# A change to a kernel

A Trainium2 kernel in Tile for eight cores. Each change is traced through the code before it is run; then its result is given, and at the end why.

## The inputs

From the reference program:

~~~python
D_MODEL = 2048
BATCH = 1
SEQ = 512
DEPTH = 1
HEAD_DIM = 128
N_HEADS_A = 8
N_HEADS_B = 8
D_A = N_HEADS_A * HEAD_DIM
D_B = N_HEADS_B * HEAD_DIM
D_MIX = D_A + D_B
Q_RANK = 512
IDX_HEADS = 16
IDX_DIM = 64
TOPK_MAX = 256
N_BUCKETS = 32
MAX_DISTANCE = 128
Q_BLOCK = 128
N_GROUPS = 4
EXPERTS_PER_GROUP = 8
N_EXPERTS = N_GROUPS * EXPERTS_PER_GROUP
EXPERT_TOPK = 2
D_EXPERT = 512
MOE_BLOCK = 128
N_MOD = 6
EPS = 1e-6
IN_COLS = (Q_RANK, HEAD_DIM, HEAD_DIM, IDX_DIM, IDX_HEADS, D_B, D_B, D_B)
D_IN = sum(IN_COLS)
kernel_name = "hymba_dsa_stickbreak_hmoe_layer"
_drawn_inputs = setup_float32
def setup_float32(seed: int = 0) -> dict:
    key = jax.random.key(0)
    ks = jax.random.split(key, 24)
    f = jnp.float32
    nrm = lambda k, shape, s: jax.random.normal(k, shape, f) * s
    L, D = DEPTH, D_MODEL
    return {
        "x": nrm(ks[0], (BATCH, SEQ, D), 1.0),
        "c": nrm(ks[1], (BATCH, D), 1.0),
        "w_mod": nrm(ks[2], (L, D, N_MOD * D), 0.5 * D ** -0.5),
        "b_mod": nrm(ks[3], (L, N_MOD * D), 0.02),
        "ln1_g": 1.0 + nrm(ks[4], (L, D), 0.02),
        "w_in": nrm(ks[5], (L, D, D_IN), D ** -0.5),
        "q_norm_g": 1.0 + nrm(ks[6], (L, Q_RANK), 0.02),
        "w_q_up": nrm(ks[7], (L, Q_RANK, D_A + IDX_HEADS * IDX_DIM), Q_RANK ** -0.5),
        "q_gain": 1.0 + nrm(ks[8], (L, HEAD_DIM), 0.02),
        "k_gain": 1.0 + nrm(ks[9], (L, HEAD_DIM), 0.02),
        "rel_bias": nrm(ks[10], (N_BUCKETS, N_HEADS_A), 0.5),
        "gn_a": 1.0 + nrm(ks[11], (L, D_A), 0.02),
        "gn_b": 1.0 + nrm(ks[12], (L, D_B), 0.02),
        "w_out": nrm(ks[13], (L, D_MIX, D), D_MIX ** -0.5),
        "ln2_g": 1.0 + nrm(ks[14], (L, D), 0.02),
        "router_g": nrm(ks[15], (L, D, N_GROUPS), D ** -0.5),
        "router_e": nrm(ks[16], (L, D, N_EXPERTS), D ** -0.5),
        "w_gate": nrm(ks[17], (L, N_EXPERTS, D, D_EXPERT), D ** -0.5),
        "w_up": nrm(ks[18], (L, N_EXPERTS, D, D_EXPERT), D ** -0.5),
        "w_down": nrm(ks[19], (L, N_EXPERTS, D_EXPERT, D), D_EXPERT ** -0.5),
    }
def setup_float32(seed=0):
    import zlib
    import numpy as np
    out = dict(_drawn_inputs(seed))
    spreads = {}
    factors = {'ln1_g': 4.006,
     'q_norm_g': 4.74,
     'q_gain': 8.0,
     'k_gain': 8.0,
     'gn_a': 8.0,
     'gn_b': 7.873,
     'ln2_g': 4.507}
    for name, (base, spread) in spreads.items():
        noise = np.random.default_rng([zlib.crc32(name.encode()), seed]).standard_normal(out[name].shape)
        drawn = base * np.exp(spread * noise) if base else spread * noise
        out[name] = __import__('jax').numpy.asarray(drawn.astype(out[name].dtype))
    for name, factor in factors.items():
        out[name] = (out[name] * factor).astype(out[name].dtype)
    return out
def setup_inputs():
    return {k: jnp.asarray(v).astype(jnp.bfloat16) for k, v in setup_float32(0).items()}
~~~

## The kernel

This version passes the check below. Parts that the changes do not touch are left out, as marked.

~~~python
import math
from contextlib import ExitStack
import numpy as np
import ml_dtypes
import concourse.bass as bass
from concourse import mybir
F32 = mybir.dt.float32
BF16 = mybir.dt.bfloat16
AF = mybir.ActivationFunctionType
ALU = mybir.AluOpType
AX = mybir.AxisListType
ALL = ("core_a", "core_b", "hbm")
GROUPS = [list(range(8))]
P = 128
NEG = -1.0e30
CAP = 64
# ... lines 17 to 31 left out
def _constants():
# ... lines 33 to 55 left out
    oh = np.zeros((33, 1024), f)
    for j in range(32):
        oh[j] = (bk == j) & (d >= 0)
    oh[32] = np.where(d < 0, NEG, 0.0)
    return f32, b16.astype(ml_dtypes.bfloat16), oh.astype(ml_dtypes.bfloat16)
def kernel(tc, ins, outs):
    nc = tc.nc
    out = outs[0]
    V, A, G, T = nc.vector, nc.scalar, nc.gpsimd, nc.tensor
    pid = nc.partition_id()
    cf, cb, coh = _constants()
    cf_d = nc.inline_tensor(cf, name="cst_f32")
    cb_d = nc.inline_tensor(cb, name="cst_b16")
    coh_d = nc.inline_tensor(coh, name="cst_oh")
    f2_d = nc.dram_tensor("bias_rows", [8, 576], BF16)
    ET = mybir.EngineType
    es = ExitStack()
    with es:
        big = es.enter_context(tc.sbuf_pool(name="big", bufs=6))
        exp_ = es.enter_context(tc.sbuf_pool(name="ex", bufs=2))
        cst = es.enter_context(tc.sbuf_pool(name="cst", bufs=1))
        psum = es.enter_context(tc.psum_pool(name="psum", bufs=8))
        es2 = ExitStack()
        wk = es2.enter_context(tc.sbuf_pool(name="wk", bufs=1))
        es3 = ExitStack()
        es3.enter_context(tc.manual_schedule(engines={ET.PE, ET.Activation, ET.DVE, ET.SP}))
        def bigt(name, shape, dt=BF16):
            return big.tile(shape, dt, name=name, tag="big")
        def ext(name, shape, dt=BF16):
            return exp_.tile(shape, dt, name=name, tag="ex")
        def ps(name="ps"):
            return psum.tile([P, 512], F32, name=name, tag="ps")
        def psb(name="psb"):
            return psum.tile([P, 1024], BF16, name=name, tag="ps")
        def w2(name):
            return wk.tile([P, 512], F32, name=name, tag="w2", bufs=4)
# ... lines 92 to 98 stand in the diff
            tc.add_manual_dep(dma.ins, gate.ins.name, mybir.DependencyInfo(mybir.DependencyClass.Sync, mybir.DependencyReason.DATA), reason="pace the loads")
        def weave(*gens):
            gens = list(gens)
            while gens:
                for g in list(gens):
# ... lines 104 to 157 stand in the diff
        V.memset(oneb[:], 1.0)
        gvec = cst.tile([P, 1], F32, name="gvec")
        V.memset(gvec[:], 1.0)
        def rstd_act(ssq, n, dst):
            A.activation(dst, ssq, AF.Ln, bias=epsb[:dst.shape[0], 0:1], scale=1.0 / n)
            return A.activation(dst, dst, AF.Exp, scale=-0.5)
# ... lines 164 to 173 left out
        def matvec(w, dst, bsl):
            pm = ps("pm")
            for v in range(2):
                for m in range(2):
                    for k in range(16):
                        i = (v * 2 + m) * 2
                        T.matmul(pm[:, i:i + 2], w[:, k, v, m::2], c2[:, k, :], start=(k == 0), stop=(k == 15))
            V.tensor_reduce(dst.rearrange("p v m -> p (v m)"), pm[:, 0:8].rearrange("p (i t) -> p i t", t=2), axis=AX.X, op=ALU.add)
            V.tensor_tensor(dst, dst, bsl, op=ALU.add)
        modo = cst.tile([P, 2, 2], F32, name="modo")
        matvec(wmA, modo[:], bmod[:, 0:2, :])
        modA = cst.tile([P, 8, 4], F32, name="modA")
# ... lines 186 to 191 stand in the diff
        sh = cst.tile([P, 16, 2], BF16, name="sh")
        shv = sh[:].rearrange("p (r m) l -> p r m l", m=2)
        V.tensor_copy(shv[:, :, :, 0], modA[:, :, 0:2])
        V.tensor_tensor(shv[:, :, :, 1], modA[:, :, 0:2], shv[:, :, :, 0], op=ALU.subtract)
        NS = 106
        wsh = wk.tile([P, 16, NS], BF16, name="wsh", tag="wsh")
        pbs = ps("pbs")
        for k in range(16):
            T.matmul(pbs[0:NS, 0:2], wraw[:, k, 0:NS], sh[:, k, :], start=(k == 0), stop=(k == 15))
        for k in range(16):
            A.activation(wsh[:, k, :], wraw[:, k, 0:NS], AF.Copy, scale=A1f[:, k:k + 1])
# ... lines 203 to 232 stand in the diff
        R1 = k2("R1", [P, 512], F32)
        V.tensor_copy(R1[:], pr[:])
        shr = k2("shr", [P, 512], F32)
        V.tensor_tensor(shr[0:NS, :], pps[0:NS, :], R1[0:NS, :], op=ALU.mult)
        V.tensor_scalar(shr[0:NS, :], shr[0:NS, :], bsh[0:NS, 0:1], None, op0=ALU.add)
# ... lines 238 to 240 left out
        gate_e1 = V.scalar_tensor_tensor(shs[0:NS, 1, :], shr[0:NS, :], gvec[0:NS, 0:1], shs[0:NS, 0, :], op0=ALU.mult, op1=ALU.subtract)
# ... lines 242 to 253 left out
        with tc.collective(replica_groups=GROUPS, shared_outs=[cq[:], ki[:], wi[:], ka[:], va[:], sc8[:]], sems=2) as cc:
            s0, s1 = cc.sems
            sh4 = shs[:].rearrange("p l (s t) -> p s l t", s=8)
            inc = 0
            for j in range(4):
                for l in range(2):
                    inc += cc.remote_dma_broadcast_einops(cq[:, j, l], sh4[16 * j:16 * j + 16, :, l], remote_sem=s0, rearrange="R p S t -> S (R p) t")
            for a in range(2):
                inc += cc.remote_dma_broadcast_einops(ki[a * 64:a * 64 + 64], shs[96:104], remote_sem=s0, repeat="R p l f -> S (R p) l f")
            inc += cc.remote_dma_broadcast_einops(wi[:], shr[104:106, :].rearrange("p (s t) -> p s t", s=8), remote_sem=s0, rearrange="R p S t -> S (R p) t")
            inc1 = cc.remote_dma_broadcast_einops(ka[:], shr[64:80, :], remote_sem=s1, repeat="R p f -> S (R p) f")
            inc1 += cc.remote_dma_broadcast_einops(va[:], shs[80:96], remote_sem=s1, repeat="R p l f -> S (R p) l f")
# ... lines 266 to 274 stand in the diff
            for v in range(2):
# ... lines 276 to 320 stand in the diff
        bqk = cst.tile([P, 3], F32, name="bqk")
        ppj = [None] * 3
# ... lines 323 to 334 stand in the diff
            nl = 2 if j < 2 else 1
            for k in ks:
                for l in range(nl):
# ... lines 338 to 348 stand in the diff
                c0 = half * 1024 + (q4 * 4 + c4) * P
                for l in range(2):
                    for j in range(4):
                        T.matmul(pq[:, c4 * 64:(c4 + 1) * 64], wq[:, j, c0:c0 + P], cq[:, j, l, :], start=(j == 0 and l == 0), stop=(j == 3 and l == 1))
            return pq
        qix = wk.tile([P, 2, 8, 64], BF16, name="qix")
        for q4 in range(2):
            pq = qup(1, q4)
            A.copy(qix[:, 0, q4 * 4:q4 * 4 + 4, :].rearrange("p c t -> p (c t)"), pq[:, 0:256])
            sub(pq[:, 0:256], qix[:, 0, q4 * 4:q4 * 4 + 4, :].rearrange("p c t -> p (c t)"), qix[:, 1, q4 * 4:q4 * 4 + 4, :].rearrange("p c t -> p (c t)"))
        pw = ps("pw")
        wi2 = wk.tile([16, 2, 64], F32, name="wi2")
        for a in range(2):
            V.tensor_copy(wi2[:, a, :], wi[:])
        T.matmul(pw[:, 0:16], wi2[:].rearrange("p a t -> p (a t)"), I32[0:16, 0:16], start=True, stop=True)
# ... lines 364 to 370 stand in the diff
        V.tensor_scalar(cmask[:], pcm[:, 0:256], -1.0e29, NEG, op0=ALU.is_lt, op1=ALU.mult)
        acc = cmask
        for cp in range(4):
            for par in range(2):
                px = ps("px")
                pr_ = slice(par * 64, par * 64 + 64)
# ... lines 377 to 381 left out
                                     start=(n_ == 0), stop=(n_ == 2))
                rl = w2("rl")
                A.activation(rl[:], px[:], AF.Relu)
                for h2 in range(2):
                    hd = (2 * cp + h2) * 2 + par
# ... lines 387 to 392 stand in the diff
        thr = cst.tile([P, 1], F32, name="thr")
        gates = {}
        def topk_gen():
            for r in range(16):
                cur = acc if r == 0 else work
                V.max(top[:, r * 8:(r + 1) * 8], cur[:])
                if r < 15:
                    V.match_replace(work[:], top[:, r * 8:(r + 1) * 8], cur[:], -3.0e38)
                yield
            psw = ps("psw")
            T.matmul(psw[:, 0:128], SWAP, top[:], start=True, stop=True)
            mrg = wk.tile([P, 130], F32, name="mrg")
            V.tensor_tensor(mrg[:, 0:127], top[:, 0:127], psw[:, 126::-1], op=ALU.min)
            V.tensor_copy(mrg[:, 127:128], top[:, 127:128])
            V.tensor_copy(mrg[:, 128:129], psw[:, 127:128])
            V.tensor_reduce(thr[:], mrg[:, 0:129], axis=AX.X, op=ALU.max)
            gates["nm"] = V.tensor_scalar(nmh[:], acc[:], thr[:, 0:1], NEG, op0=ALU.is_lt, op1=ALU.mult)
# ... lines 410 to 416 left out
        modB = cst.tile([P, 4, 2], F32, name="modB")
        A2 = cst.tile([P, 2], F32, name="A2")
        s2 = cst.tile([P, 2, 2], BF16, name="s2")
        e3 = cst.tile([P, 38], F32, name="e3")
        xTo = k2("xTo", [P, 2, 512])
        def prep_gen():
            pe8 = ps("pe8")
            T.matmul(pe8[:, 0:64], ONES[0:8, :], sc8[:], start=True, stop=True)
# ... lines 425 to 437 stand in the diff
            yield
            for q4 in range(2):
# ... lines 440 to 446 stand in the diff
                rd = w2("rdq")
                V.scalar_tensor_tensor(rd[:, 0:256].rearrange("p (h t) -> p h t", h=4), pn[:, 0:256].rearrange("p (h t) -> p h t", h=4), 1.0 / 128.0,
                                       epq[:].unsqueeze(1).to_broadcast([P, 4, 64]), op0=ALU.mult, op1=ALU.add)
                A.activation(rd[:, 0:256], rd[:, 0:256], AF.Ln)
                A.activation(rd[:, 0:256], rd[:, 0:256], AF.Exp, scale=-0.5)
                yield
                V.scalar_tensor_tensor(rd[:, 0:256], pq[:, 0:256], g2s[:, 0:1], rd[:, 0:256], op0=ALU.mult, op1=ALU.mult)
                qs_ = slice(q4 * 256, q4 * 256 + 256)
                A.copy(qan[:, 0, qs_], rd[:, 0:256])
                G.tensor_tensor(out=qan[:, 1, qs_], in0=rd[:, 0:256], in1=qan[:, 0, qs_], op=ALU.subtract)
                yield
            pva = psb("pva")
            for l in range(2):
                for i in range(4):
                    T.transpose(pva[:, (l * 4 + i) * P:(l * 4 + i + 1) * P], va[:, l, i * P:(i + 1) * P], I16)
            A.copy(vaT[:].rearrange("p l i d -> p (l i d)"), pva[:])
            yield
        hl = []
        def evac(j):
            t = w2(f"ev{j}")
            if j == 0:
                V.scalar_tensor_tensor(t[:], ppj[j][:], sc, R1[:], op0=ALU.mult, op1=ALU.mult)
            else:
                V.tensor_tensor(t[:], ppj[j][:], R1[:], op=ALU.mult)
            h_, l_ = b1(f"h{j}"), b1(f"l{j}")
            A.activation(h_[:], t[:], AF.Identity, bias=bqk[:, j:j + 1])
            V.scalar_tensor_tensor(l_[:], t[:], bqk[:, j:j + 1], h_[:], op0=ALU.add, op1=ALU.subtract)
            hl.append((h_, l_))
        vbT = k2("vbT", [P, 2, 4, P])
        obs = k2("obs", [P, 2, 512])
# ... lines 477 to 542 stand in the diff
                    T.matmul(pob[:, i * P:512], vbT[:, l, i, :], al[i][:], start=(i == 0 and l == 0), stop=(i == 3 and l == 1))
            V.tensor_copy(gb32[:], gnb[:])
            A.activation(obs[:, 0, :], pob[:], AF.Copy, scale=gb32[:, 0:1])
            sqb = b1("sqb")
            A.activation(sqb[:], pob[:], AF.Square)
            gates["obs"] = V.scalar_tensor_tensor(obs[:, 1, :], pob[:], gb32[:, 0:1], obs[:, 0, :], op0=ALU.mult, op1=ALU.subtract)
# ... lines 549 to 553 left out
        rab = k2("rab", [P, 8, 64], F32)
        rao = wk.tile([P, 64], F32, name="rao")
        sb8 = k2("sb8", [8, 512], F32)
        def soft_gen():
            psa = ps("psa")
            st_ = {}
            def s1(j):
# ... lines 561 to 577 left out
            def s3(j):
                pe, sm = st_[j]
                V.reciprocal(sm[:], sm[:])
                dg = wk.tile([P, P], BF16, name="dg", tag="dg", bufs=2)
                V.tensor_scalar(dg[:], I16, sm[:, 0:1], None, op0=ALU.mult)
                ptt = ps("ptt")
# ... lines 584 to 590 stand in the diff
                poa = ps("poa")
                for i in range(4):
                    for l in range(2):
                        T.matmul(poa[:, 0:P], vaT[:, l, i, :], pT[:, i * P:(i + 1) * P], start=(i == 0 and l == 0), stop=(i == 3 and l == 1))
                og_ = wk.tile([P, 2, 64], F32, name="og_", tag="og_", bufs=2)
                V.tensor_tensor(og_[:], poa[:, 0:P].rearrange("p (h t) -> p h t", h=2), gna[:, 2 * j:2 * j + 2].unsqueeze(2).to_broadcast([P, 2, 64]), op=ALU.mult)
# ... lines 597 to 628 left out
            yield
            s4(3)
            s5(2)
            s5(3)
            yield
            gates["rao"] = rstd_act(psa[:, 0:64], 1024.0, rao[:])
# ... lines 635 to 648 stand in the diff
        V.tensor_copy(e3[:, 0:2], modB[:, 1, :])
        prb = ps("prb")
        for m in range(2):
            for l in range(2):
                T.matmul(prb[:, 0:36], s2[:, m, l:l + 1].to_broadcast([P, P]), rout[:, m, :], start=(m == 0 and l == 0), stop=(m == 1 and l == 1))
# ... lines 654 to 672 stand in the diff
            for m in range(2):
                for h4 in range(4):
                    for l in range(2):
                        o0 = l * 256 + h4 * 64
                        T.matmul(pA[m][:], wo[:, g * 4 + h4, m::2], oag[:, g, :, o0:o0 + 64],
# ... lines 678 to 689 left out
        pB = [ps(f"pB{m}") for m in range(2)]
        for m in range(2):
            for h in range(8):
                for l in range(2):
                    T.matmul(pB[m][:], wo[:, 8 + h, m::2], obg[:, h, l * 512:l * 512 + 512], start=(h == 0 and l == 0), stop=(h == 7 and l == 1))
# ... lines 695 to 701 stand in the diff
            V.scalar_tensor_tensor(t[:], pB[m][:], modB[:, 0, m:m + 1], RB[:], op0=ALU.mult, op1=ALU.mult)
            V.tensor_tensor(x1[:, m, :], x1[:, m, :], t[:], op=ALU.add)
            A.activation(x1h[:, m, :], x1[:, m, :], AF.Copy, scale=A2[:, m:m + 1])
            V.scalar_tensor_tensor(x1l[:, m, :], x1[:, m, :], A2[:, m:m + 1], x1h[:, m, :], op0=ALU.mult, op1=ALU.subtract)
            A.activation(sq2[:, m, :], x1[:, m, :], AF.Square)
            ptr = psb("ptr")
# ... lines 708 to 721 left out
        with tc.collective(replica_groups=GROUPS, shared_outs=[partg[:], h2a[:]], sems=3) as cc:
            i0 = cc.remote_dma_broadcast_einops(partg[:], part[:], remote_sem=cc.sems[0], repeat="R p f -> S p R f")
            im = [cc.remote_dma_broadcast_einops(h2a[:, m], h2r[:, m].rearrange("p b c -> p (b c)"), remote_sem=cc.sems[1 + m], repeat="R p f -> S p R f") for m in range(2)]
            cc.wait_inc(cc.sems[0], i0, acquire=[partg[:]])
            for m in range(2):
                cc.wait_inc(cc.sems[1 + m], im[m], acquire=[h2a[:, m]])
        lgs = cst.tile([P, 148], F32, name="lgs")
        V.tensor_reduce(lgs[:], partg[:].rearrange("p r c -> p c r"), axis=AX.X, op=ALU.add)
        es3.close()
        es2.close()
# ... lines 732 to 738 stand in the diff
            load_expert(bigt, i)
        r2 = cst.tile([P, 4], F32, name="r2")
        rstd_act(lgs[:, 144:148], 2048.0, r2[:])
        lg = wk2.tile([P, 4, 36], F32, name="lg")
        V.tensor_tensor(lg[:], lgs[:, 0:144].rearrange("p (b c) -> p b c", b=4), r2[:].unsqueeze(2).to_broadcast([P, 4, 36]), op=ALU.mult)
        V.tensor_tensor(lg[:], lg[:], rbias[:].unsqueeze(1).to_broadcast([P, 4, 36]), op=ALU.add)
# ... lines 745 to 769 left out
        V.tensor_tensor(den, se, sg, op=ALU.mult)
# ... lines 771 to 795 left out
        rsl = wk2.tile([P, 256], F32, name="rsl")
        A.copy(rsl[:], prs[:, 0:256])
        XT = wk2.tile([P, 16, 256], BF16, name="XT")
        for m in range(2):
            for r in range(8):
                k = r * 2 + m
# ... lines 802 to 808 stand in the diff
        V.tensor_copy(gah[:, :, 0, :], ga[:])
        sub(ga[:], gah[:, :, 0, :], gah[:, :, 1, :])
        ST = wk2.tile([P, 2, 512], BF16, name="ST")
        gsl = wk2.tile([P, 2], F32, name="gsl")
        for pr_ in range(2):
            cs_ = slice(pr_ * 128, pr_ * 128 + 128)
# ... lines 815 to 845 left out
                py = ps("py")
# ... lines 847 to 855 left out
        Y = ext("Y", [P, 2, 8, 512])
# ... lines 857 to 863 left out
        with tc.collective(replica_groups=GROUPS, shared_outs=[Yr[:]], sems=2) as cc:
            inc = [cc.remote_dma_broadcast_einops(Yr[:, m], Y[:, m], remote_sem=cc.sems[m], rearrange="R p S f -> S p R f") for m in range(2)]
            for m in range(2):
                cc.wait_inc(cc.sems[m], inc[m], acquire=[Yr[:, m]])
# ... lines 868 to 881 left out
        with tc.collective(replica_groups=GROUPS, shared_outs=[fin[:]], sems=2) as cc:
            inc = [cc.remote_dma_broadcast_einops(fin[:, g], orf[:, g], remote_sem=cc.sems[g], repeat="R p f -> S p R f") for g in range(2)]
            for g in range(2):
                cc.wait_inc(cc.sems[g], inc[g], acquire=[fin[:, g]])
# ... lines 886 to 888 left out
def x_in_rows(ins, i):
    return ins["x"][0][i * P:(i + 1) * P, :]
~~~

## The check

Each version is built for the chip and then run in the instruction-level simulator with its race detector on. The run must end, and the outputs must be finite and agree with the reference within bounds. A version can fail by a data race, a semaphore race, a deadlock, NaN or inf, wrong values, a read of memory that it has not written, or a refusal by the build. The simulator fills memory that was never written with NaN and refuses most reads of bytes that still belong to an earlier tile. Tile gives a tile its slot at its first write; tiles of one tag take their slots in the order in which the code first writes them, while other ready work may be reordered; a deadlock over slots is found when the kernel is built. The race detector takes semaphore waits and drains, with what follows from them, as order. Queue order serves between TensorE's matmuls and transposes, except in the row-tile case below; on another engine it does not order a compute instruction's write after an earlier compute instruction's read, whatever the distance. It also counts as data races, when nothing orders them, two engines on one PSUM bank and 32-partition quadrant, reads included; two matmuls from different row tiles of one tiling mode into one bank and quadrant; and two Pool instructions in which different Q7 cores both read or both write the same 16 partitions, the cores being counted from each operand's start partition. A wait on an engine's compute instruction covers its earlier compute instructions. Most reads of SBUF or PSUM bytes last written under another tensor's name are refused, padding included.

## Change 1, to the kernel above

~~~diff
--- before.py
+++ after.py
@@ -92,7 +92,7 @@
         def b1(name):
             return wk.tile([P, 512], BF16, name=name, tag="b1", bufs=7)
         def k2(name, shape, dt=BF16):
-            return wk.tile(shape, dt, name=name, tag="k2", bufs=10)
+            return wk.tile(shape, dt, name=name, tag="k2", bufs=9)
         def sub(hi_of, hi, lo):
             return V.tensor_tensor(lo, hi_of, hi, op=ALU.subtract)
         def after(dma, gate):
@@ -104,54 +104,50 @@
                     if next(g, "end") == "end":
                         gens.remove(g)
         A.preload_act_table_set(LNEXP)
-        c_sb = cst.tile([P, 16], BF16, name="c_sb")
-        nc.sync.dma_start(out=c_sb[:], in_=ins["c"][0].rearrange("(p k) -> p k", k=16))
+        def small(name, ap, shape):
+            t = cst.tile(shape, BF16, name=name)
+            nc.sync.dma_start(out=t[:], in_=ap)
+            return t
+        c_sb = small("c_sb", ins["c"][0].rearrange("(p k) -> p k", k=16), [P, 16])
+        xr = bigt("xr", [P, 4, 2048])
+        nc.sync.dma_start(out=xr[:, 0, :], in_=x_in_rows(ins, 0))
         wm = ins["w_mod"][0].rearrange("(p k) c -> p k c", k=16)
         wmA = bigt("wmA", [P, 16, 2, 256])
         for v in range(2):
             nc.sync.dma_start(out=wmA[:, :, v, :], in_=wm[:, :, bass.ds(pid * 256 + v * 2048, 256)])
         own = bass.ds(pid * 256, 256)
+        cbs = small("cbs", cb_d[:, :], [P, 9 * P + CAP])
+        bmod = cst.tile([P, 6, 2], BF16, name="bmod")
+        ln1 = cst.tile([P, 8, 2], BF16, name="ln1")
+        with nc.allow_non_contiguous_dma(reason="small vectors"):
+            nc.sync.dma_start(out=bmod[:], in_=ins["b_mod"][0].rearrange("(v q) -> v q", v=6)[:, own].rearrange("v (p m) -> p v m", m=2))
+            nc.sync.dma_start(out=ln1[:], in_=ins["ln1_g"][0].rearrange("(r p m) -> p r m", r=8, m=2))
+        rel = cst.tile([33, 8], BF16, name="rel")
+        V.memset(rel[:], 1.0)
+        nc.sync.dma_start(out=rel[0:32, :], in_=ins["rel_bias"][:, :])
+        oh = wk.tile([33, 1024], BF16, name="oh", tag="k2", bufs=9)
+        nc.sync.dma_start(out=oh[:], in_=coh_d[:, :])
         wraw = bigt("wraw", [P, 16, 490])
         w_in = ins["w_in"][0].rearrange("(r p m) c -> m p r c", r=8, m=2)
         wrv = wraw[:].rearrange("p (r m) c -> m p r c", m=2)
         for dst, n, base in ((0, 64, 0), (64, 16, 512), (80, 16, 640), (96, 8, 768), (104, 2, 832)):
             for m in range(2):
                 nc.sync.dma_start(out=wrv[m][:, :, dst:dst + n], in_=w_in[m][:, :, bass.ds(pid * n + base, n)])
-        def small(name, ap, shape):
-            t = cst.tile(shape, BF16, name=name)
-            nc.sync.dma_start(out=t[:], in_=ap)
-            return t
-        cbs = cst.tile([P, 9 * P + CAP], BF16, name="cbs")
-        nc.scalar.dma_start(out=cbs[:], in_=cb_d[:, :])
+        for i in range(1, 4):
+            nc.sync.dma_start(out=xr[:, i, :], in_=x_in_rows(ins, i))
         cfs = cst.tile([P, 3 * P], F32, name="cfs")
-        nc.scalar.dma_start(out=cfs[:], in_=cf_d[:, :])
-        bmod = cst.tile([P, 6, 2], BF16, name="bmod")
-        ln1 = cst.tile([P, 8, 2], BF16, name="ln1")
-        with nc.allow_non_contiguous_dma(reason="small vectors"):
-            nc.scalar.dma_start(out=bmod[:], in_=ins["b_mod"][0].rearrange("(v q) -> v q", v=6)[:, own].rearrange("v (p m) -> p v m", m=2))
-            nc.scalar.dma_start(out=ln1[:], in_=ins["ln1_g"][0].rearrange("(r p m) -> p r m", r=8, m=2))
+        nc.sync.dma_start(out=cfs[:], in_=cf_d[:, :])
         I32, SWAP, ONES = (cfs[:, j * P:(j + 1) * P] for j in range(3))
         cm = {n: cbs[:, j * P:(j + 1) * P] for j, n in enumerate(B16)}
         I16, ONES16 = cm["ident"], cm["ones"]
         IOTA = cbs[:, 9 * P:9 * P + CAP]
-        xr = bigt("xr", [P, 4, 2048])
-        for i in range(4):
-            nc.sync.dma_start(out=xr[:, i, :], in_=x_in_rows(ins, i))
         with nc.allow_non_contiguous_dma(reason="small vectors"):
             gq = small("gq", ins["q_norm_g"][0][bass.ds(pid * 64, 64)].rearrange("(p o) -> p o", o=1), [64, 1])
-            rel = cst.tile([33, 8], BF16, name="rel")
-            V.memset(rel[:], 1.0)
-            nc.sync.dma_start(out=rel[0:32, :], in_=ins["rel_bias"][:, :])
-            oh = wk.tile([33, 1024], BF16, name="oh", tag="w2", bufs=4)
-            nc.sync.dma_start(out=oh[:], in_=coh_d[:, :])
-            qgn = small("qgn", ins["q_gain"][0].rearrange("(p o) -> p o", o=1), [P, 1])
-            kgn = small("kgn", ins["k_gain"][0].rearrange("(p o) -> p o", o=1), [P, 1])
+        for m in range(2):
+            nc.sync.dma_start(out=wrv[m][:, :, 106:234], in_=w_in[m][:, :, bass.ds(pid * P + 848, P)])
         wq = bigt("wq", [P, 4, 2048])
         for r in range(8):
             nc.sync.dma_start(out=wq[r * 16:(r + 1) * 16], in_=ins["w_q_up"][0][r * 64:(r + 1) * 64, :].rearrange("(j p) c -> p j c", p=16))
-        for j in range(2):
-            for m in range(2):
-                nc.sync.dma_start(out=wrv[m][:, :, 106 + j * P:106 + (j + 1) * P], in_=w_in[m][:, :, bass.ds(pid * P + (848 + j * 1024), P)])
         epsb = cst.tile([P, 1], F32, name="epsb")
         V.memset(epsb[:], EPS)
         oneb = cst.tile([P, 1], F32, name="oneb")
@@ -186,6 +182,31 @@
         with tc.collective(replica_groups=GROUPS, shared_outs=[modA[:]], sems=1) as cc:
             inc = cc.remote_dma_broadcast_einops(modA[:], modo[:].rearrange("p v m -> p (v m)"), remote_sem=cc.sems[0], repeat="R p f -> S p R f")
             cc.wait_inc(cc.sems[0], inc, acquire=[modA[:]])
+        xT = bigt("xT", [P, 16, 512])
+        ssq = cst.tile([P, 4], F32, name="ssq")
+        rs1 = cst.tile([P, 4], F32, name="rs1")
+        def x_tr(i):
+            for hf in range(2):
+                pt = psb("pxt")
+                for k8 in range(8):
+                    k = hf * 8 + k8
+                    r, m = k // 2, k % 2
+                    T.transpose(pt[:, k8 * P:(k8 + 1) * P], xr[:, i, r * 256 + m:(r + 1) * 256:2], I16)
+                (V.tensor_copy if hf else A.copy)(xT[:, hf * 8:hf * 8 + 8, i * P:(i + 1) * P], pt[:].rearrange("p (k t) -> p k t", k=8))
+        def x_sq(i):
+            junk = wk.tile([P, 2048], BF16, name="junk", tag="m4", bufs=1)
+            if i % 2:
+                A.activation(junk[:], xr[:, i, :], AF.Square, accum_out=ssq[:, i:i + 1])
+            else:
+                V.scalar_tensor_tensor(junk[:], xr[:, i, :], 1.0, xr[:, i, :], op0=ALU.mult, op1=ALU.mult, accum_out=ssq[:, i:i + 1])
+        x_tr(0)
+        x_sq(0)
+        F = wk.tile([8, 1024], BF16, name="F", tag="k2", bufs=9)
+        for j in range(2):
+            pf = ps("pf")
+            T.matmul(pf[0:8, :], rel[:], oh[:, j * 512:(j + 1) * 512], start=True, stop=True)
+            A.copy(F[:, j * 512:(j + 1) * 512], pf[0:8, :])
+        nc.gpsimd.dma_start(out=f2_d[:, :], in_=F[:, bass.ds(448 - pid * 64, 576)])
         A1 = cst.tile([P, 8, 2], F32, name="A1")
         V.scalar_tensor_tensor(A1[:], modA[:, :, 2:4], 1.0, ln1[:], op0=ALU.add, op1=ALU.mult)
         A1f = A1[:].rearrange("p r m -> p (r m)")
@@ -203,30 +224,26 @@
             V.scalar_tensor_tensor(wraw[:, k, 0:NS], wraw[:, k, 0:NS], A1f[:, k:k + 1], wsh[:, k, :], op0=ALU.mult, op1=ALU.subtract)
         bsh = cst.tile([P, 1], F32, name="bsh")
         V.tensor_reduce(bsh[0:NS, :], pbs[0:NS, 0:2], axis=AX.X, op=ALU.add)
-        xT = bigt("xT", [P, 16, 512])
-        ssq = cst.tile([P, 4], F32, name="ssq")
-        rs1 = cst.tile([P, 4], F32, name="rs1")
         pps = ps("pps")
-        for i in range(4):
-            for hf in range(2):
-                pt = psb("pxt")
-                for k8 in range(8):
-                    k = hf * 8 + k8
-                    r, m = k // 2, k % 2
-                    T.transpose(pt[:, k8 * P:(k8 + 1) * P], xr[:, i, r * 256 + m:(r + 1) * 256:2], I16)
-                (V.tensor_copy if hf else A.copy)(xT[:, hf * 8:hf * 8 + 8, i * P:(i + 1) * P], pt[:].rearrange("p (k t) -> p k t", k=8))
-            if i % 2:
-                ts = slice((i - 1) * P, (i + 1) * P)
-                for k in range(16):
-                    T.matmul(pps[0:NS, ts], wsh[:, k, :], xT[:, k, ts], start=(k == 0), stop=False)
-                    T.matmul(pps[0:NS, ts], wraw[:, k, 0:NS], xT[:, k, ts], start=False, stop=(k == 15))
-        for i in range(4):
-            junk = wk.tile([P, 2048], BF16, name="junk", tag="m4", bufs=1)
-            if i % 2:
-                A.activation(junk[:], xr[:, i, :], AF.Square, accum_out=ssq[:, i:i + 1])
-            else:
-                V.scalar_tensor_tensor(junk[:], xr[:, i, :], 1.0, xr[:, i, :], op0=ALU.mult, op1=ALU.mult, accum_out=ssq[:, i:i + 1])
+        def sh_mm(h, ks):
+            ts = slice(h * 256, h * 256 + 256)
+            for k in ks:
+                T.matmul(pps[0:NS, ts], wsh[:, k, :], xT[:, k, ts], start=(k == 0), stop=False)
+                T.matmul(pps[0:NS, ts], wraw[:, k, 0:NS], xT[:, k, ts], start=False, stop=(k == 15))
+        x_tr(1)
+        x_sq(1)
+        sh_mm(0, range(8))
+        x_tr(2)
+        x_sq(2)
+        sh_mm(0, range(8, 16))
+        x_tr(3)
+        x_sq(3)
         rstd_act(ssq[:], 2048.0, rs1[:])
+        sh_mm(1, range(16))
+        biasT = wk.tile([P, 4, 512], BF16, name="biasT", tag="m4", bufs=1)
+        for h in range(8):
+            src = bass.AP(f2_d[:, :].tensor, h * 576, [[1, 64], [1, 512]])
+            nc.gpsimd.dma_start(out=biasT[(h % 2) * 64:(h % 2) * 64 + 64, h // 2, :], in_=src)
         pr = ps("pr")
         for i in range(4):
             T.matmul(pr[:, i * P:(i + 1) * P], rs1[:, i:i + 1].to_broadcast([P, P]), I32, start=True, stop=True)
@@ -266,9 +283,20 @@
             inc1 += cc.remote_dma_broadcast_einops(sc8[:], sqr1[:].rearrange("p (s t) -> p s t", s=8), remote_sem=s1, rearrange="R p S t -> S (R p) t")
             cc.wait_inc(s0, inc, acquire=[cq[:], ki[:], wi[:]])
             cc.wait_inc(s1, inc1, acquire=[ka[:], va[:], sc8[:]])
-        for m in range(2):
-            d = nc.sync.dma_start(out=wrv[m][:, :, 362:490], in_=w_in[m][:, :, bass.ds(pid * P + 2896, P)])
-            after(d, gate_e1)
+        for j in (1, 2):
+            for m in range(2):
+                d = nc.sync.dma_start(out=wrv[m][:, :, 106 + j * P:106 + (j + 1) * P], in_=w_in[m][:, :, bass.ds(pid * P + (848 + j * 1024), P)])
+                if j == 2:
+                    after(d, gate_e1)
+        with nc.allow_non_contiguous_dma(reason="small vectors"):
+            qgn = small("qgn", ins["q_gain"][0].rearrange("(p o) -> p o", o=1), [P, 1])
+            kgn = small("kgn", ins["k_gain"][0].rearrange("(p o) -> p o", o=1), [P, 1])
+            ln2 = small("ln2", ins["ln2_g"][0][own].rearrange("(p m) -> p m", m=2), [P, 2])
+            gna = small("gna", ins["gn_a"][0].rearrange("(h p) -> p h", p=P), [P, 8])
+            gnb = small("gnb", ins["gn_b"][0][bass.ds(pid * P, P)].rearrange("(p o) -> p o", o=1), [P, 1])
+            rout = cst.tile([P, 2, 36], BF16, name="rout")
+            nc.sync.dma_start(out=rout[:, :, 0:4], in_=ins["router_g"][0][own, :].rearrange("(p m) c -> p m c", m=2))
+            nc.sync.dma_start(out=rout[:, :, 4:36], in_=ins["router_e"][0][own, :].rearrange("(p m) c -> p m c", m=2))
         wmB = []
         for j in range(2):
             wmB.append(bigt(f"wmB{j}", [P, 16, 2, 256]))
@@ -276,45 +304,27 @@
                 nc.sync.dma_start(out=wmB[j][:, :, v, :], in_=wm[:, :, bass.ds(pid * 256 + (2 * j + v + 2) * 2048, 256)])
         wo = wk.tile([P, 16, 256], BF16, name="wo")
         nc.sync.dma_start(out=wo[:], in_=ins["w_out"][0].rearrange("(k p) c -> p k c", p=P)[:, :, own])
-        with nc.allow_non_contiguous_dma(reason="small vectors"):
-            ln2 = small("ln2", ins["ln2_g"][0][own].rearrange("(p m) -> p m", m=2), [P, 2])
-            gna = small("gna", ins["gn_a"][0].rearrange("(h p) -> p h", p=P), [P, 8])
-            gnb = small("gnb", ins["gn_b"][0][bass.ds(pid * P, P)].rearrange("(p o) -> p o", o=1), [P, 1])
-            rout = cst.tile([P, 2, 36], BF16, name="rout")
-            nc.sync.dma_start(out=rout[:, :, 0:4], in_=ins["router_g"][0][own, :].rearrange("(p m) c -> p m c", m=2))
-            nc.sync.dma_start(out=rout[:, :, 4:36], in_=ins["router_e"][0][own, :].rearrange("(p m) c -> p m c", m=2))
         ew = {}
         order = [(0, 0), (1, 0), (0, 1), (1, 1), (0, 2), (1, 2), (2, 0), (3, 0), (2, 1), (3, 1), (2, 2), (3, 2)]
-        def load_expert(pool_tile, i, gates=()):
+        pieces = []
+        def load_expert(pool_tile, i):
             e, which = order[i]
             name = ("w_gate", "w_up", "w_down")[which]
-            ds_ = []
-            if which < 2:
-                t = pool_tile(f"ew{e}{which}", [P, 16, 512])
-                src = ins[name][0, e].rearrange("(r p m) c -> p r (m c)", r=8, m=2)
-                tv = t[:].rearrange("p (r m) c -> p r (m c)", m=2)
-                for hf in range(2):
-                    ds_.append(nc.sync.dma_start(out=tv[:, hf * 4:hf * 4 + 4], in_=src[:, hf * 4:hf * 4 + 4]))
-            else:
-                t = pool_tile(f"ew{e}{which}", [P, 4, 2048])
-                src = ins[name][0, e].rearrange("(p k) c -> p k c", k=4)
-                for hf in range(2):
-                    cs_ = slice(hf * 1024, hf * 1024 + 1024)
-                    ds_.append(nc.sync.dma_start(out=t[:, :, cs_], in_=src[:, :, cs_]))
+            shape = [P, 16, 512] if which < 2 else [P, 4, 2048]
+            t = pool_tile(f"ew{e}{which}", shape)
+            for q in range(4):
+                if which < 2:
+                    src = ins[name][0, e].rearrange("(r p m) c -> p r (m c)", r=8, m=2)[:, 2 * q:2 * q + 2]
+                    dst = t[:].rearrange("p (r m) c -> p r (m c)", m=2)[:, 2 * q:2 * q + 2]
+                else:
+                    cs_ = slice(q * 512, q * 512 + 512)
+                    src = ins[name][0, e].rearrange("(p k) c -> p k c", k=4)[:, :, cs_]
+                    dst = t[:, :, cs_]
+                d = nc.sync.dma_start(out=dst, in_=src)
+                if len(pieces) >= 3:
+                    after(d, pieces[-3])
+                pieces.append(d)
             ew[e, which] = t
-            for d, g in zip(ds_, gates):
-                if g is not None:
-                    after(d, g)
-        F = wk.tile([8, 1024], BF16, name="F", tag="m4", bufs=1)
-        for j in range(2):
-            pf = ps("pf")
-            T.matmul(pf[0:8, :], rel[:], oh[:, j * 512:(j + 1) * 512], start=True, stop=True)
-            V.tensor_copy(F[:, j * 512:(j + 1) * 512], pf[0:8, :])
-        nc.scalar.dma_start(out=f2_d[:, :], in_=F[:, bass.ds(448 - pid * 64, 576)])
-        biasT = wk.tile([P, 4, 512], BF16, name="biasT", tag="m4", bufs=1)
-        for h in range(8):
-            src = bass.AP(f2_d[:, :].tensor, h * 576, [[1, 64], [1, 512]])
-            nc.sync.dma_start(out=biasT[(h % 2) * 64:(h % 2) * 64 + 64, h // 2, :], in_=src)
         sc = 128.0 ** -0.5
         whi = bigt("whi", [P, 16, 384])
         pbq = ps("pbq")
@@ -323,12 +333,19 @@
         def qb_bias(j):
             for k in range(16):
                 T.matmul(pbq[:, 2 * j:2 * j + 2], wraw[:, k, 106 + j * P:106 + (j + 1) * P], sh[:, k, :], start=(k == 0), stop=(k == 15))
-        def qb_scale():
-            for j in range(2):
-                c_ = slice(106 + j * P, 106 + (j + 1) * P)
-                for k in range(16):
-                    A.activation(whi[:, k, j * P:(j + 1) * P], wraw[:, k, c_], AF.Copy, scale=A1f[:, k:k + 1])
-                    V.scalar_tensor_tensor(wraw[:, k, c_], wraw[:, k, c_], A1f[:, k:k + 1], whi[:, k, j * P:(j + 1) * P], op0=ALU.mult, op1=ALU.subtract)
+        def qb_scale(j, ks):
+            c_ = slice(106 + j * P, 106 + (j + 1) * P)
+            for k in ks:
+                A.activation(whi[:, k, j * P:(j + 1) * P], wraw[:, k, c_], AF.Copy, scale=A1f[:, k:k + 1])
+            if j == 0:
+                for k in ks:
+                    V.scalar_tensor_tensor(wraw[:, k, c_], wraw[:, k, c_], A1f[:, k:k + 1], whi[:, k, 0:P], op0=ALU.mult, op1=ALU.subtract)
+            else:
+                kk = slice(ks[0], ks[-1] + 1)
+                tmp = w2("wtmp")
+                tv = tmp[:].rearrange("p (k c) -> p k c", k=4)
+                G.tensor_tensor(out=tv, in0=wraw[:, kk, c_], in1=A1f[:, kk].unsqueeze(2).to_broadcast([P, 4, P]), op=ALU.mult)
+                G.tensor_tensor(out=wraw[:, kk, c_], in0=tv, in1=whi[:, kk, P:2 * P], op=ALU.subtract)
         def qb_mm(j, ks):
             if ppj[j] is None:
                 ppj[j] = ps(f"pp{j}")
@@ -338,11 +355,8 @@
                     w_ = whi[:, k, j * P:(j + 1) * P] if l == 0 else wraw[:, k, 106 + j * P:106 + (j + 1) * P]
                     T.matmul(ppj[j][:], w_, xT[:, k, :], start=(k == 0 and l == 0), stop=(k == 15 and l == nl - 1))
         qb_bias(0)
-        qb_bias(1)
-        qb_scale()
-        V.tensor_reduce(bqk[:, 0:2], pbq[:, 0:4].rearrange("p (j t) -> p j t", t=2), axis=AX.X, op=ALU.add)
-        V.tensor_scalar(bqk[:, 0:1], bqk[:, 0:1], sc, None, op0=ALU.mult)
-        qb_mm(0, range(0, 10))
+        qb_scale(0, range(16))
+        qb_mm(0, range(0, 9))
         def qup(half, q4):
             pq = ps("pq")
             for c4 in range(4):
@@ -364,7 +378,10 @@
         pcm = ps("pcm")
         for a in range(2):
             T.matmul(pcm[a * 64:a * 64 + 64, 0:256], cm["flip"][0:64, 0:64], biasT[0:64, 0, a * 256:a * 256 + 256], start=True, stop=True)
-        qb_mm(0, range(10, 16))
+        qb_mm(0, range(9, 16))
+        qb_bias(1)
+        V.tensor_reduce(bqk[:, 0:2], pbq[:, 0:4].rearrange("p (j t) -> p j t", t=2), axis=AX.X, op=ALU.add)
+        V.tensor_scalar(bqk[:, 0:1], bqk[:, 0:1], sc, None, op0=ALU.mult)
         wsc = wk.tile([P, 16], F32, name="wsc")
         V.tensor_copy(wsc[:], pw[:, 0:16])
         cmask = wk.tile([P, 256], F32, name="cmask")
@@ -387,6 +404,7 @@
                     nacc = wk.tile([P, 256], F32, name="acc", tag="acc", bufs=2)
                     V.scalar_tensor_tensor(nacc[:], rl[:, h2 * 256:h2 * 256 + 256], wsc[:, hd:hd + 1], acc[:], op0=ALU.mult, op1=ALU.add)
                     acc = nacc
+            qb_scale(1, range(4 * cp, 4 * cp + 4))
         work = wk.tile([P, 256], F32, name="work")
         top = wk.tile([P, 128], F32, name="top")
         nmh = wk.tile([P, 256], BF16, name="nmh")
@@ -425,13 +443,11 @@
             V.tensor_scalar(epq[:], pe8[:, 0:64], EPS / 512.0, EPS * EPS, op0=ALU.mult, op1=ALU.add)
             sqk = w2("sqk")
             A.activation(sqk[:], ka[:], AF.Square)
-            qb_mm(1, range(0, 4))
             pnk = ps("pnk")
             T.matmul(pnk[:], ONES, sqk[:], start=True, stop=True)
             rdk = w2("rdk")
             rstd_act(pnk[:], 128.0, rdk[:])
             yield
-            qb_mm(1, range(4, 8))
             G.tensor_tensor(out=rdk[:], in0=ka[:], in1=rdk[:], op=ALU.mult)
             A.copy(kan[:, 0, :], rdk[:])
             G.tensor_tensor(out=kan[:, 1, :], in0=rdk[:], in1=kan[:, 0, :], op=ALU.subtract)
@@ -440,7 +456,6 @@
                 pq = qup(0, q4)
                 sq_ = w2("sqq")
                 A.activation(sq_[:, 0:256], pq[:, 0:256], AF.Square)
-                qb_mm(1, range(8 + 4 * q4, 12 + 4 * q4))
                 pn = ps("pnq")
                 T.matmul(pn[:, 0:256], ONES, sq_[:, 0:256], start=True, stop=True)
                 yield
@@ -477,66 +492,94 @@
         sqbr = k2("sqbr", [1, 512], F32)
         gb32 = cst.tile([P, 1], F32, name="gb32")
         spx = wk.tile([P, 2, 1280], BF16, name="spx", tag="wsh")
-        def vproj_gen():
+        def mod_b(j):
+            matvec(wmB[j], modB[:, 2 * j:2 * j + 2, :], bmod[:, 2 + 2 * j:4 + 2 * j, :])
+        def pe_gen():
+            for q in range(4):
+                qb_mm(1, range(4 * q, 4 * q + 4))
+                yield
+                if q == 0:
+                    evac(0)
             qb_bias(2)
-            V.tensor_reduce(bqk[:, 2:3], pbq[:, 4:6].rearrange("p (j t) -> p j t", t=2), axis=AX.X, op=ALU.add)
-            V.tensor_tensor(whi[:, :, 256:384], wraw[:, :, 362:490], A1f.unsqueeze(2).to_broadcast([P, 16, P]), op=ALU.mult)
-            yield
+            for k in range(16):
+                A.activation(whi[:, k, 256:384], wraw[:, k, 362:490], AF.Copy, scale=A1f[:, k:k + 1])
+                if k % 4 == 3:
+                    yield
             for q in range(4):
                 qb_mm(2, range(4 * q, 4 * q + 4))
                 yield
-            evac(2)
-            V.tensor_copy(xTo[:], xT[:, bass.ds(pid * 2, 2), :])
-            yield
-            pv = psb("pv")
-            for l, v_ in enumerate(hl[2]):
-                for i in range(4):
-                    T.transpose(pv[:, (l * 4 + i) * P:(l * 4 + i + 1) * P], v_[:, i * P:(i + 1) * P], I16)
-            A.copy(vbT[:].rearrange("p l i d -> p (l i d)"), pv[:])
-            yield
-        def stick_gen(vp):
-            evac(0)
-            yield
             evac(1)
-            yield
-            (qh, ql), (kh, kl) = hl[0], hl[1]
+            mod_b(0)
+            yield
+            mod_b(1)
+            V.tensor_reduce(bqk[:, 2:3], pbq[:, 4:6].rearrange("p (j t) -> p j t", t=2), axis=AX.X, op=ALU.add)
+            yield
+        def stick_gen():
             sph, spl, al, zz = {}, {}, {}, {}
             off = {3: 0, 2: 128, 1: 384, 0: 768}
+            (qh, ql), (kh, kl) = hl[0], hl[1]
+            sps = {}
             def zmm(i):
                 z = zz[i] = ps(f"z{i}")
                 ks = slice(i * P, (i + 1) * P)
                 for n_, (l, r) in enumerate(((kh, qh), (kh, ql), (kl, qh))):
                     T.matmul(z[:, i * P:512], l[:, ks], r[:, i * P:512], start=(n_ == 0), stop=(n_ == 2))
-            zmm(3)
-            for i in (3, 2, 1, 0):
+            def sp1(i):
                 n = 512 - 128 * i
-                if i:
-                    zmm(i - 1)
-                z = zz[i]
-                zr = z[:, i * P:512]
-                az, sp = w2("az"), w2("sp")
-                A.activation(az[:, 0:n], zr, AF.Abs)
-                A.activation(az[:, 0:n], az[:, 0:n], AF.Exp, scale=-1.0)
+                az = sps[i] = w2("az")
+                V.tensor_scalar(az[:, 0:n], zz[i][:, i * P:512], 40.0, None, op0=ALU.min)
+                A.activation(az[:, 0:n], az[:, 0:n], AF.Exp)
                 A.activation(az[:, 0:n], az[:, 0:n], AF.Ln, bias=oneb[:, 0:1])
-                next(vp, None)
-                yield
-                V.scalar_tensor_tensor(sp[:, 0:n], zr, 0.0, az[:, 0:n], op0=ALU.max, op1=ALU.add)
+            def sp2(i):
+                n = 512 - 128 * i
+                sp = sps[i]
+                V.tensor_tensor(sp[:, 0:n], zz[i][:, i * P:512], sp[:, 0:n], op=ALU.max)
                 V.tensor_tensor(sp[:, 0:P], sp[:, 0:P], cm["strict"], op=ALU.mult)
                 sph[i], spl[i] = (spx[:, l, off[i]:off[i] + n] for l in range(2))
-                A.copy(sph[i], sp[:, 0:n])
+                V.tensor_copy(sph[i], sp[:, 0:n])
                 sub(sp[:, 0:n], sph[i], spl[i])
-                next(vp, None)
-                yield
+            def fin_(i):
+                n = 512 - 128 * i
+                z = zz[i]
                 T.matmul(z[:, i * P:(i + 1) * P], I16, cm["nmask"], start=False, stop=False, skip_group_check=True)
                 for j in range(3, i - 1, -1):
                     for q_, s_ in enumerate((sph[j], spl[j])):
                         T.matmul(z[:, j * P:512], cm["ntri"] if j == i else cm["nones"], s_, start=False,
                                  stop=(j == i and q_ == 1), skip_group_check=True)
                 al[i] = wk.tile([P, n], BF16, name=f"al{i}")
-                A.activation(al[i][:], zr, AF.Exp)
-                yield
-            for _ in vp:
-                pass
+                A.activation(al[i][:], z[:, i * P:512], AF.Exp)
+            zmm(0)
+            sp1(0)
+            zmm(1)
+            yield
+            sp1(1)
+            zmm(2)
+            yield
+            sp2(0)
+            sp1(2)
+            zmm(3)
+            yield
+            evac(2)
+            yield
+            sp2(1)
+            sp1(3)
+            yield
+            V.tensor_copy(xTo[:], xT[:, bass.ds(pid * 2, 2), :])
+            pv = psb("pv")
+            for l, v_ in enumerate(hl[2]):
+                for i in range(4):
+                    T.transpose(pv[:, (l * 4 + i) * P:(l * 4 + i + 1) * P], v_[:, i * P:(i + 1) * P], I16)
+            A.copy(vbT[:].rearrange("p l i d -> p (l i d)"), pv[:])
+            yield
+            sp2(2)
+            yield
+            sp2(3)
+            fin_(3)
+            fin_(2)
+            yield
+            fin_(1)
+            fin_(0)
+            yield
             pob = ps("pob")
             for i in range(4):
                 for l in range(2):
@@ -584,7 +627,7 @@
                 for i in range(4):
                     T.matmul(ptt[:, i * P:(i + 1) * P], pe[:, i * P:(i + 1) * P], dg[:], start=True, stop=True)
                 pT = b1("pT")
-                A.copy(pT[:], ptt[:])
+                (V.tensor_copy if j % 2 else A.copy)(pT[:], ptt[:])
                 st_[j] = [pT]
             def s4(j):
                 pT = st_[j][0]
@@ -635,14 +678,13 @@
         def seq(*gens):
             for g in gens:
                 yield from g
-        prep, topk = prep_gen(), topk_gen()
-        weave(topk, prep)
+        weave(topk_gen(), prep_gen(), pe_gen())
+        load_expert(bigt, 0)
+        load_expert(bigt, 1)
+        load_expert(bigt, 2)
         soft = soft_gen()
-        for _ in range(2):
-            next(soft)
-        weave(soft, stick_gen(vproj_gen()))
-        for j in range(2):
-            matvec(wmB[j], modB[:, 2 * j:2 * j + 2, :], bmod[:, 2 + 2 * j:4 + 2 * j, :])
+        next(soft)
+        weave(soft, stick_gen())
         V.scalar_tensor_tensor(A2[:], modB[:, 2, :], 1.0, ln2[:], op0=ALU.add, op1=ALU.mult)
         V.tensor_copy(s2[:, :, 0], modB[:, 1, :])
         sub(modB[:, 1, :], s2[:, :, 0], s2[:, :, 1])
@@ -654,19 +696,19 @@
         V.tensor_copy(e3[:, 2:38], prb[:, 0:36])
         e3g = cst.tile([P, 8, 38], F32, name="e3g")
         oag = ext("oag", [P, 2, 8, 512])
-        with tc.collective(replica_groups=GROUPS, shared_outs=[oag[:], rab[:], e3g[:]], sems=2) as cc:
+        with tc.collective(replica_groups=GROUPS, shared_outs=[oag[:], rab[:]], sems=2) as cc:
             s0, s1 = cc.sems
             incs = [cc.remote_dma_broadcast_einops(oag[:, g], oas[:, g].rearrange("p l h t -> p (l h t)"), remote_sem=cc.sems[g], repeat="R p f -> S p R f") for g in range(2)]
             incs[1] += cc.remote_dma_broadcast_einops(rab[:], rao[:], remote_sem=s1, repeat="R p f -> S p R f")
-            incs[1] += cc.remote_dma_broadcast_einops(e3g[:], e3[:], remote_sem=s1, repeat="R p f -> S p R f")
             cc.wait_inc(s0, incs[0], acquire=[oag[:, 0]])
-            cc.wait_inc(s1, incs[1], acquire=[oag[:, 1], rab[:], e3g[:]])
+            cc.wait_inc(s1, incs[1], acquire=[oag[:, 1], rab[:]])
         obg = ext("obg", [P, 8, 1024])
-        with tc.collective(replica_groups=GROUPS, shared_outs=[obg[:], sb8[:]], sems=1) as cc:
+        with tc.collective(replica_groups=GROUPS, shared_outs=[obg[:], sb8[:], e3g[:]], sems=1) as cc:
             inc = cc.remote_dma_broadcast_einops(obg[:], obs[:].rearrange("p l f -> p (l f)"), remote_sem=cc.sems[0], repeat="R p f -> S p R f")
             inc += cc.remote_dma_broadcast_einops(sb8[:], sqbr[:], remote_sem=cc.sems[0], repeat="R p f -> S (R p) f")
-            cc.wait_inc(cc.sems[0], inc, acquire=[obg[:], sb8[:]])
-        for i in range(5):
+            inc += cc.remote_dma_broadcast_einops(e3g[:], e3[:], remote_sem=cc.sems[0], repeat="R p f -> S p R f")
+            cc.wait_inc(cc.sems[0], inc, acquire=[obg[:], sb8[:], e3g[:]])
+        for i in range(3, 6):
             load_expert(bigt, i)
         pA = [ps(f"pA{m}") for m in range(2)]
         for g in range(2):
@@ -695,7 +737,7 @@
         x1h = k2("x1h", [P, 2, 512])
         x1l = k2("x1l", [P, 2, 512])
         sq2 = k2("sq2", [P, 2, 512])
-        h2r = k2("h2r", [P, 2, 4, P])
+        h2r = cst.tile([P, 2, 4, P], BF16, name="h2r")
         prt = ps("prt")
         for m in range(2):
             t = w2("ta")
@@ -732,7 +774,6 @@
         wk2 = es.enter_context(tc.sbuf_pool(name="wk2", bufs=1, reuse_waits="tile"))
         def big2(name, shape):
             return wk2.tile(shape, BF16, name=name, tag="big2", bufs=2)
-        load_expert(bigt, 5)
         for i in (6, 7):
             load_expert(big2, i)
         for i in range(8, 12):
@@ -802,7 +843,7 @@
                 pxt = ps("pxt2")
                 for b in range(4):
                     T.matmul(pxt[:, 0:256], h2a[:, m, r, b * P:(b + 1) * P], selv[:, b, :], start=(b == 0), stop=(b == 3))
-                t = wk2.tile([P, 256], F32, name="xtt", tag="xtt", bufs=3)
+                t = wk2.tile([P, 256], F32, name="xtt", tag="xtt", bufs=2)
                 V.tensor_tensor(t[:], pxt[:, 0:256], rsl[:], op=ALU.mult)
                 A.activation(XT[:, k, :], t[:], AF.Identity, bias=e3g[:, r, m:m + 1])
         gah = wk2.tile([P, 4, 2, 4], BF16, name="gah")
~~~

### Trace

1. The diff, in order.
- `k2` goes from 10 to 9 buffers.
- Input loads are reordered and moved to `nc.sync`; `xr` is now the first `big` tile; `oh` moves from tag `w2` to `k2`.
- `xT`, `x_tr` and `x_sq` now run before the scaling of `wsh`; `F` moves from `m4` to `k2`; the `f2_d` write goes to the gpsimd queue.
- `pps` is filled by `sh_mm` in pieces; the `biasT` loads go to gpsimd.
- `wraw` columns 234:362 load after the first row collective; small vectors move earlier.
- `load_expert` uses four pieces, each waiting on the third before it.
- `qb_scale(1)` runs on G inside the `cp` loop; `qb_bias(1)` comes later.
- `qb_mm(1)`, `evac(0)`, `evac(1)`, `qb_mm(2)` and both `mod_b` move into `pe_gen`.
- `stick_gen` has four live z banks and a new softplus.
- Odd `pT` copies go to V; `e3g` changes collective; experts 0 to 2 load earlier; `h2r` goes to `cst`; `xtt` drops to 2 buffers.

2. Does a `big` slot cycle form? First writes: `xr`, `wmA`, `wraw`, `wq`, `xT`, `wmB0` fill six. `wmB1` and `whi` need `wmA` and `xr`. `wmA` ends with `matvec(wmA, ...)`; `xr` ends with `x_tr(3)` and `x_sq(3)`. Neither needs an SP load queued behind `wmB1`: after it come `wo` and then experts. Experts 0, 1 and 2 come after `weave(topk_gen(), prep_gen(), pe_gen())`; by then `wq` (`qup(0)`), `wraw` and `whi` (`qb_mm(2)`) and both `wmB` (`mod_b`) have their last readers in code. Only `xT` still has one, the `xTo` copy, and experts 3 to 5 are traced after it. The slots suffice.

3. Do the piece gates point backwards? For piece 3, `len(pieces)` is 3 and `pieces[-3]` is piece 0; piece 4 waits on piece 1. Every gate is an earlier load on the same queue, so no cycle comes from it.

4. `pps`: `sh_mm(0, range(8))` starts columns 0:256 at k=0, transposes into other `ps` tiles intervene, then k=8..15 closes it. `sh_mm(1)` then sends `start` into the same bank. The Trainium skill's PSUM page says a first matmul clears the written-bits of the bank, not its data; the first group is finished, so its sums remain. Token columns 0:256 need `x_tr(0)` and `x_tr(1)`, both before; 256:512 need 2 and 3, also before.

5. `pbq`: `qb_bias(1)` and `qb_bias(2)` each start in the bank after the previous group has stopped. The reduce of columns 0:4 follows `qb_bias(1)`; that of 4:6 follows `qb_bias(2)` and precedes `evac(2)`. Do the biases still see raw weights? `qb_bias(1)` stands before the `cp` loop in which `qb_scale(1, ...)` overwrites columns 234:362. Columns 362:490 are never overwritten. Closed.

6. `qb_scale(1, range(4*cp, 4*cp+4))`: for cp=0, `kk` is 0:4, for cp=3 it is 12:16; `tv` is [P,4,128] in a 512-wide F32 tile. All G operands are SBUF. The first G op reads `wraw` and writes `tmp`; the second reads `tmp` and overwrites `wraw`. Is that write after the first's read ordered? The `tmp` dependency makes the second wait on the first's completion, and `whi` makes it wait on A's read. Both ops start at partition 0, so each core keeps its 16 partitions.

7. Bias path: `F` is written on 8 partitions for both 512 halves, then sent to `f2_d`; the rows for h=7 read from 4032 to 4606, inside 4608. A DRAM write then a read on one queue is not ordered by the queue, and the skill's DMA page demands the completion wait. Tile tracks accesses to `f2_d`, and the raw AP names that same tensor, so the wait is emitted. `biasT` shares the single `m4` slot after four `junk` tiles, all traced earlier with no need of `biasT`.

8. `k2` slots: `oh` ends at the `pf` matmuls and `F` at its DMA, both early. `h2r` (2*4*128*2 = 2048 bytes) leaves the tag, offsetting the lost buffer near the end. Some `k2` tiles are in left-out lines, so the peak cannot be fully counted.

9. Softplus: `az = min(z,40)`, Exp, Ln with bias 1, then max with z. At z=100, exp(40) is about 2.4e17, Ln gives 40, max gives 100. At z=-50, Exp is near 0 and Ln gives 0; max gives 0. At z=0 it is 0.693. Finite and right.

10. Stick order: z0, z1; z2; z3; `sp2` reads each z before `fin_` alters it. `fin_(3)` needs `sph[3]`, just made; `fin_(0)` needs all four. `spx` offsets 0, 128, 384, 768 with widths 128, 256, 384, 512 end at 1280. The z banks are separate tiles, so starts do not disturb each other. `hl` is appended in order 0, 1, 2: `evac(0)` and `evac(1)` in `pe_gen`, `evac(2)` two rounds before `hl[2]` is read.

11. PSUM pressure: four z tiles and `ppj[2]` hold five slots when round 4 begins; three remain for `soft_gen`. `evac(2)` frees one; then `pv` takes one briefly, and `pob` is taken after every `fin_`. `ptt` and `poa` are consumed where they are made. The logits tiles are in left-out lines, so three at once cannot be shown. For `w2`, `az1`, `az2` and the `evac(2)` tile make three of four; for `b1`, q and k end at `zmm(3)`, before `h2` and `l2`.

12. The `e3g` move: `e3` is written before both collectives, and the second waits with `e3g[:]` acquired before any later read. `modB` is complete after `mod_b(1)`, before `A2`. `evac(1)` has `bqk` column 1 from before the loop.

13. Space: `wk` loses 2048 bytes and `cst` gains 2048. In the second phase `cst` keeps that gain while `xtt` gives back 256*4 = 1024, so growth is 1024 bytes. The complete total cannot be formed.

14. No printed line gives a fault. The riskiest new access is the pair of z banks held longer beside `ppj[2]`; the line that relieves it is `evac(2)` in round 4, with at most five slots held by these tiles before. Remaining doubt lies in slots of left-out `soft_gen` lines and 1 KiB of second-phase space. The forecast is that the version passes.

Verdict before the run: it passes the check (chance of passing: 77 in 100).

### Result

The version passed the check.

## Why change 1 passed

A near version read memory that it had not written, or went out of bounds:

~~~text
concourse.bass_interp.WorkerFailure: Worker process crashed during simulation: 1 (exit code 1), 2 (exit code 1), 3 (exit code 1), 4 (exit code 1), 5 (exit code 1), 6 (exit code 1), 7 (exit code 1), 8 (exit code 1)
Worker 1 raised RuntimeError: Attempt to read data for sbuf tensor bqk_559 (id: 60) accessed memory that's uninitialized
(The other workers' errors are in this exception's `raised`, and on stderr.)
~~~

From that version to this one:

~~~diff
--- before.py
+++ after.py
@@ -513,4 +513,5 @@
             yield
             mod_b(1)
+            V.tensor_reduce(bqk[:, 2:3], pbq[:, 4:6].rearrange("p (j t) -> p j t", t=2), axis=AX.X, op=ALU.add)
             yield
         def stick_gen():
~~~

`bqk` is one tile of three columns: one reduce writes columns 0 and 1, and another writes column 2. The place that the near version broke is column 2, where this change splits the writer from the reader. Before, `vproj_gen` held both the `V.tensor_reduce(bqk[:, 2:3], pbq[:, 4:6]...` line and `evac(2)`. Now the reduce ends `pe_gen`, after `mod_b(1)`, while `evac(2)` stands in `stick_gen`.

The chain holds in code order. `qb_bias(2)` fills `pbq[:, 4:6]`, then the reduce writes column 2. `weave(topk_gen(), prep_gen(), pe_gen())` runs all three generators to their end before `weave(soft, stick_gen())` begins, so the write is traced before `evac(2)` reads `bias=bqk[:, j:j + 1]` and again in the `scalar_tensor_tensor`. Tile turns that into a wait.

The near version differs by this single line. Columns 0 and 1 were still written by the reduce over `pbq[:, 0:4]`, so only column 2 was left empty. The refusal names `bqk_559` as uninitialized; in the printed lines the first reader of column 2 is the activation in `evac(2)`, which the message does not name. The rule, from the stated check and the message: most reads of bytes never written are refused, such as a read of the bias operand here, even when other columns of the tile are written.

On a chip. No chip run of this version is shown, and a pass in the simulator leaves that open.

The trace in hindsight. Step 5 decided it: it places the reduce of `pbq` columns 4:6 after `qb_bias(2)` and before `evac(2)`, the very line the near version lacks. False is step 1, "small vectors move earlier": `qgn` and `kgn` move later, from before `wq` to after the row collective; the forecast does not rest on it. Also false in step 1 is that `x_tr` and `x_sq` run before the scaling of `wsh`: only `x_tr(0)` and `x_sq(0)` do, and blocks 1 to 3 follow it. Step 2 is wrong to name `qb_mm(2)` as a reader of `wraw`: with `nl` equal to 1 it reads only `whi`, and the last reader of `wraw` in `pe_gen` is the activation that fills `whi[:, k, 256:384]`. That activation is still traced before the experts, so the slot count stands. These recounts hold: 4606 under 4608, `spx` ending at 1280, 2048 bytes for `h2r`. Steps 8, 11 and 13 left slots and space open because of left-out lines; the pass settles those doubts for the build and the simulator.

To carry over. When a change splits a generator so that the write of one column of a shared small tile and its read land in different generators, check each column's writer separately and that its generator is run out before the reader's starts.
